# A change to a kernel

A Trainium2 kernel in raw Bass for eight cores. Each change is traced through the code before it is run; then its result is given, and at the end why.

## The inputs

From the reference program:

~~~python
D_MODEL = 1024
BATCH = 16
SEQ = 256
DEPTH = 1
DEC_BATCH = 2
DEC_SEQ = 1024
PAST_LEN = 256
GRID_W = 64
HEAD_DIM = 64
H_A = 8
H_B = 8
KV_B = 2
G_B = H_B // KV_B
W_A = H_A * HEAD_DIM
W_B = H_B * HEAD_DIM
KV_W_B = KV_B * HEAD_DIM
MIX_WIDTH = W_A + W_B
IN_WIDTH = 3 * W_A + W_B + 2 * KV_W_B
NA_ROWS = 8
NA_COLS = 16
SWA_WINDOW = 128
BLOCK = 128
D_FF = 2816
ROPE_THETA = 10000.0
EPS = 1e-6
NEG_INF = -1e30
def setup_inputs(seed: int = 0) -> dict:
    key = jax.random.key(seed)
    ks = jax.random.split(key, 24)
    nrm = lambda k, shape, s: jax.random.normal(k, shape, jnp.float32) * s
    gain = lambda k, shape: 1.0 + 0.01 * jax.random.normal(k, shape, jnp.float32)
    return {
        'x_prompt': nrm(ks[0], (BATCH, SEQ, D_MODEL), 1.0),
        'x_sample': nrm(ks[1], (DEC_BATCH, DEC_SEQ, D_MODEL), 1.0),
        'cache_a_k': nrm(ks[2], (DEC_BATCH, DEPTH, PAST_LEN, H_A, HEAD_DIM), 1.0),
        'cache_a_v': nrm(ks[3], (DEC_BATCH, DEPTH, PAST_LEN, H_A, HEAD_DIM), 1.0),
        'cache_b_k': nrm(ks[4], (DEC_BATCH, DEPTH, PAST_LEN, KV_B, HEAD_DIM), 1.0),
        'cache_b_v': nrm(ks[5], (DEC_BATCH, DEPTH, PAST_LEN, KV_B, HEAD_DIM), 1.0),
        'c': nrm(ks[6], (DEC_BATCH, D_MODEL), 1.0),
        'c_ctx': nrm(ks[7], (D_MODEL,), 1.0),
        'w_mod': nrm(ks[8], (DEPTH, D_MODEL, 6 * D_MODEL), 0.5 * D_MODEL ** -0.5),
        'b_mod': nrm(ks[9], (DEPTH, 6 * D_MODEL), 0.01),
        'g_mix_pre': gain(ks[10], (DEPTH, D_MODEL)),
        'g_mix_post': gain(ks[11], (DEPTH, D_MODEL)),
        'g_ffn_pre': gain(ks[12], (DEPTH, D_MODEL)),
        'g_ffn_post': gain(ks[13], (DEPTH, D_MODEL)),
        'w_in': nrm(ks[14], (DEPTH, D_MODEL, IN_WIDTH), D_MODEL ** -0.5),
        'rpb_a': nrm(ks[15], (DEPTH, H_A, 2 * NA_ROWS - 1, 2 * NA_COLS - 1), 0.1),
        'sink_b': nrm(ks[16], (DEPTH, KV_B, G_B), 0.5),
        'g_grp_a': gain(ks[17], (DEPTH, W_A)),
        'g_grp_b': gain(ks[18], (DEPTH, W_B)),
        'w_out': nrm(ks[19], (DEPTH, MIX_WIDTH, D_MODEL), MIX_WIDTH ** -0.5),
        'w_up': nrm(ks[20], (DEPTH, D_MODEL, 2 * D_FF), D_MODEL ** -0.5),
        'conv_w': nrm(ks[21], (DEPTH, 3, 2 * D_FF), 3 ** -0.5),
        'conv_b': nrm(ks[22], (DEPTH, 2 * D_FF), 0.01),
        'w_down': nrm(ks[23], (DEPTH, D_FF, D_MODEL), D_FF ** -0.5),
    }
~~~

## The kernel

This version passes the check below. Parts that the changes do not touch are left out, as marked.

~~~python
import numpy as np
import concourse.bass as bass
import concourse.mybir as mybir
from concourse.bass_utils import run_bass_kernel_spmd
F32 = mybir.dt.float32
BF16 = mybir.dt.bfloat16
AF = mybir.ActivationFunctionType
ALU = mybir.AluOpType
EPS = 1e-6
NEG = -30000.0
D = 1024
NW = 768
NO = 258
NKB = 514
DFF = 2816
NPAIR = 22
NWU = 14
NH2 = 772
HBW = 1161
SWW = 774
IN_SPECS = [
    ("xp", [512, D]), ("xw", [NW, D]), ("xh", [2, D]),
# ... lines 23 to 29 left out
OUT_SPECS = [
# ... lines 31 to 34 left out
class Sem:
    def __init__(self, nc, name, plan):
        self.h = nc.alloc_semaphore(name)
        self.name = name
        self.plan = plan
        self.n = 0
    def tick(self, key, n=1):
        self.n += n
        self.plan[(self.name, key)] = self.n
        return n
    def at(self, key):
        return self.plan[(self.name, key)] if self.plan["full"] else self.plan.get((self.name, key), 1)
class Eng:
    def __init__(self, e):
        self.e = e
        self.seen = {}
    def wait_ge(self, sem, key):
        v = sem.at(key)
        if self.seen.get(sem.name, 0) < v:
            self.e.wait_ge(sem.h, v)
            self.seen[sem.name] = v
class Arena:
    def __init__(self, nc, lo, hi):
        self.nc, self.pos, self.hi = nc, lo, hi
    def take(self, name, shape, dtype, align=32):
        size = int(np.prod(shape[1:])) * mybir.dt.size(dtype)
        t = self.nc.alloc_sbuf_tensor_at(name, list(shape), dtype, offset=self.pos)
        self.pos += (size + align - 1) // align * align
        assert self.pos <= self.hi, (name, self.pos, self.hi)
        return t
def h2col(t):
    return 128 * t + t // 2 + (1 if t >= 4 else 0)
PAIRS_O = [4, 5, 6, 7, 0, 1, 2, 3]
UNITS_O = [(i, part) for i in PAIRS_O for part in (("c0", "c1", "b1", "b2") if i >= 4 else ("c0", "c1", "u1", "u2", "u3"))]
NUP = 16
def oa_segs(part):
    return {
        "c0": (258, [("C", 0, 0, 258, 0)]),
        "c1": (258, [("C", 1, 0, 258, 0)]),
        "u1": (452, [("W", 0, 0, 129, 0), ("W", 1, 0, 257, 129), ("W", 5, 193, 258, 386), ("W", 5, 0, 1, 451)]),
        "u2": (451, [("W", 2, 0, 258, 0), ("W", 4, 65, 258, 258)]),
        "u3": (258, [("W", 3, 0, 258, 0)]),
        "b1": (388, [("B", 0, 0, 129, 0), ("B", 1, 0, 257, 129), ("X", 0, 0, 258, 386)]),
        "b2": (386, [("B", 2, 1, 258, 0), ("B", 3, 129, 258, 257)]),
    }[part]
def unit_of(u):
    return (u // 8, u % 8, None) if u < NUP else (2,) + UNITS_O[u - NUP]
def first_of_pair(u):
    return u < NUP or unit_of(u)[2] == "c0"
def last_of_pair(u):
    return u < NUP or unit_of(u)[2] in ("b2", "u3")
def pair_no(u):
    return u if u < NUP else NUP + PAIRS_O.index(unit_of(u)[1])
def group_no(n):
    return n // 4
def attn(lo, hi):
    out, late = [], []
    for u in range(lo, hi + 2):
        st = []
        if u < hi:
            st.append(("qk", u))
        if u - 2 >= lo:
            st.append(("pv", u - 2))
            if last_of_pair(u - 2):
                n = pair_no(u - 2)
                st.append(("fin", n))
                if n % 4 == 3:
                    late.append((len(out) + 1, ("gn", n // 4)))
        st += [x for k, x in late if k == len(out)]
        out.append(st)
    out.append([x for k, x in late if k == len(out)])
    return out
def norm(i):
    return [("nq", i), ("nr", i), ("nx", i)]
def schedule():
    s = norm(0) + [("nq", 1), ("nr", 1), ("nx", 1), ("tp", 0)] + norm(2) + [("tp", 1)] + norm(3) + [("tp", 2), ("tp", 3)]
    s += [("cm", 2), ("cm", 3), ("cm", 0), ("cm", 1), ("mod", 0, 0)]
    s += [("kv", t) for t in range(4)] + [("K", t) for t in range(4)]
    for c in range(4):
        s += [("qa", c), ("KT", c)]
    s += [("V", t) for t in range(4)]
    more = {k: [("qb", k)] for k in range(4)}
    for j in range(6):
        for d, x in ((1, ("nq", 4 + j)), (2, ("nr", 4 + j)), (3, ("nx", 4 + j)), (4, ("tp", 4 + j))):
            more.setdefault(j + d, []).insert(0, x)
    more[6].append(("mod", 1, 0))
    more[9].append(("mod", 1, 1))
    wp = [("kaW", c, 0) for c in range(4)] + [("gt", 4)] + [("kaW", c, 1) for c in range(4)] + [("gt", 5)] + [("qaO", c) for c in range(4)]
    wp += [("qbO", c) for c in range(4)] + [("kbW", 0), ("kbW", 1), ("vbW",), ("cm", 6), ("vx",)]
    wp += [("vaW", t) for t in range(3)] + [("cm", 7)] + [("vaW", t) for t in range(3, 6)]
    pa = attn(0, NUP)
    done = 0
    for k, st in enumerate(pa):
        s += st + more.get(k, [])
        if k >= 7:
            upto = (k - 6) * len(wp) // (len(pa) - 7)
            s += wp[done:upto]
            done = upto
    more = {2: [("cm", 8)], 9: [("cm", 9)]}
    for y in range(4):
        k = 4 + 8 * y
        for d, x in ((0, [("wo", y, 0)]), (4, [("wo", y, 1)]), (6, [("rs", y)]), (7, [("res", y), ("nq", 10 + y)]), (9, [("nr", 10 + y)]),
                     (10, [("nx", 10 + y)]), (12, [("t2", y)] + ([("m2P", 0)] if y == 1 else []))):
            more.setdefault(k + d, []).extend(x)
    oa = attn(NUP, NUP + len(UNITS_O))
    for k, st in enumerate(oa[:-1]):
        s += st + more.pop(k, [])
    assert sorted(more) == [len(oa) - 1, len(oa) + 1], more
    s += more[len(oa) - 1] + [("gt", 10)] + more[len(oa) + 1] + [("gt", 11)] + oa[-1] + [("m2P", 1)]
    s += [("wo", 6, 0), ("wo", 6, 1), ("wo", 4, 0), ("wo", 4, 1), ("rs", 6), ("res", 6), ("wo", 5, 0), ("rs", 4), ("res", 4), ("nq", 14), ("wo", 5, 1)]
    s += [("nr", 14), ("nx", 14), ("nq", 15), ("rs", 5), ("nr", 15), ("nx", 15), ("up", 0), ("res", 5), ("t2", 6), ("nq", 16), ("nr", 16), ("nx", 16), ("up", 1), ("t2", 4), ("up", 2), ("t2", 5)]
    return s
SCHED = schedule()
UP_PP = [3, 0, 1, 2]
def bank_table():
    banks, before, owner = {}, {}, {}
    tn = pn = sn = an = 0
    for st in SCHED:
        k = st[0]
        if k in ("nq", "nr", "nx", "mod", "m2P", "rs", "res", "fin"):
            continue
        if k == "cm" and st[1] < 4:
            b = (st[1] % 2,)
        elif k == "KT" or k == "tp" and st[1] < 4:
            b = (2 + tn % 2,)
            tn += 1
        elif k in ("K", "kv", "qa", "V"):
            b = (4 + pn % 4,)
            pn += 1
        elif k in ("qk", "gn"):
            b = (2 * (sn % 2), 2 * (sn % 2) + 1)
            sn += 1
# ... lines 167 to 182 left out
        for x in b:
            p = owner.get(x)
            if p is not None and p not in prev and p != st:
                prev.append(p)
            owner[x] = st
        before[st] = prev
    return banks, before, owner
BANKS, BEFORE, LAST_OWNER = bank_table()
def evict_table():
    ev, n = {}, 0
    for st in SCHED:
        k = st[0]
        if k in ("K", "kv", "qa", "KT", "V", "qb", "tp"):
            ev[st] = "act" if n % 2 else "dve"
            n += 1
        elif k in ("qaO", "kaW", "vbW", "vx", "vaW"):
            ev[st] = "act" if n % 3 == 0 else "dve"
            n += 1
        elif k == "t2":
            ev[st] = "both" if st[1] >= 4 else "act" if st[1] % 2 else "dve"
    return ev
EV = evict_table()
ROPES = [st for st in SCHED if st[0] in ("qbO", "kbW")]
Y_OF_NORM = {10: 0, 11: 1, 12: 2, 13: 3, 14: 6, 15: 4, 16: 5}
NORM_OF_Y = {y: i for i, y in Y_OF_NORM.items()}
def emit(nc, plan):
    di = {n: nc.dram_tensor(n, list(sh), F32, kind="ExternalInput") for n, sh in IN_SPECS}
    do = {n: nc.dram_tensor(n, list(sh), F32, kind="ExternalOutput") for n, sh in OUT_SPECS}
    gscr = nc.dram_tensor("gscr", [2, 2, 2, 512], F32, kind="Internal")
    pp = [nc.alloc_psum_tensor("pp%d" % i, [128, 1024], F32) for i in range(4)]
    ps = [pp[i // 2].ap()[:, 512 * (i % 2):512 * (i % 2) + 512] for i in range(8)]
    psb = [pp[i // 2].ap().bitcast(BF16)[:, 1024 * (i % 2):1024 * (i % 2) + 1024] for i in range(8)]
    pe, act, dve, pool, sp = Eng(nc.tensor), Eng(nc.scalar), Eng(nc.vector), Eng(nc.gpsimd), Eng(nc.sync)
    def sem(name):
        return Sem(nc, name, plan)
    pe_tp, pe_cm, pe_pj, pe_qk, pe_pv, pe_gn, pe_wo, pe_up, pe_down = (
        sem("pe_" + x) for x in ("tp", "cm", "pj", "qk", "pv", "gn", "wo", "up", "down"))
    act_norm, act_ev, act_attn, act_y, act_ffn = (sem("act_" + x) for x in ("norm", "ev", "attn", "y", "ffn"))
    dve_norm, dve_ev, dve_attn, dve_y, dve_ffn = (sem("dve_" + x) for x in ("norm", "ev", "attn", "y", "ffn"))
    pool_cast, pool_rope, pool_sq, pool_gate, pool_halo, pool_a = (sem("pool_" + x) for x in ("cast", "rope", "sq", "gate", "halo", "a"))
    l_id, l_cst, l_rope, l_ckv, l_swm, l_wo, l_wd, l_xh = (sem("l_" + x) for x in ("id", "cst", "rope", "ckv", "swm", "wo", "wd", "xh"))
    l_xp = [sem("l_xp%d" % i) for i in range(4)]
    l_xw = [sem("l_xw%d" % i) for i in range(6)]
    l_wm = [sem("l_wm%d" % i) for i in range(4)]
    l_w = {k: sem("l_w" + k) for k in ("ka", "qa", "va", "kv", "qb")}
    l_hb = [sem("l_hb%d" % i) for i in range(2)]
    l_wu = [sem("l_wu%d" % i) for i in range(NWU)]
    l_bg = [sem("l_bg%d" % i) for i in range(2)]
    l_gate = [sem("l_gate%d" % i) for i in range(2)]
    s_k, s_kv, s_v = sem("s_k"), sem("s_kv"), sem("s_v")
    s_y = sem("s_y")
    s_gate = [sem("s_gate%d" % i) for i in range(2)]
    keep = Arena(nc, 16512, 55936)
    cst = keep.take("cst_s", [128, 304], F32)
    identb = keep.take("identb", [128, 128], BF16)
    ones64 = keep.take("ones64", [128, 64], BF16)
    onesb = keep.take("onesb", [128, 128], BF16)
# ... lines 240 to 242 left out
    AB = keep.take("AB", [128, 2, 2, 16], F32)
# ... lines 244 to 265 left out
    q = Arena(nc, R2, R2 + 23904)
    QT_O = q.take("QT_O", [128, 8, NO], BF16)
    KT_W = q.take("KT_W", [128, 4, NW], BF16)
    KB_W = q.take("KB_W", [128, NKB], BF16, 64)
    V_W = q.take("V_W", [128, 6, 512], BF16)
    V_B = q.take("V_B", [128, 512], BF16)
    V_X = q.take("V_X", [128, 128], BF16)
    KT_C = q.take("KT_C", [128, 5, 256], BF16)
    V_C = q.take("V_C", [128, 2, 640], BF16)
    xs_ = Arena(nc, R2, R2 + 16384)
    xws = [xs_.take("xws%d" % i, [128, D], F32) for i in range(4)]
    a = Arena(nc, R2 + 23904, R2 + 90880)
    PT = [a.take("PT%d" % i, [128, 2, 512], BF16) for i in range(4)]
    k_lo = a.pos
    OT = [a.take("OT%d" % i, [128, 4, NO], F32) for i in range(2)]
    g_ = Arena(nc, k_lo, a.pos)
    graw = g_.take("graw", [2, 2, 512], F32)
    ytmp2 = Arena(nc, k_lo + 4 * NO * 4, a.pos).take("ytmp2", [2, D], F32)
    v_lo = a.pos
    OTnP = a.take("OTnP", [128, 8, 512], BF16)
    rt_lo = a.pos
    OTnO = a.take("OTnO", [128, 8, NO], BF16, 128)
    rt_hi = a.pos
    sq = a.take("sq", [128, 4, NO], BF16, 64)
    Rb = [a.take("Rb%d" % i, [128, NO], F32) for i in range(2)]
    rg = a.take("rg", [128, NO], F32)
    wm = [a.take("wm%d" % i, [128, 8, 512], BF16) for i in range(2)]
# ... lines 293 to 297 left out
    junk = a.take("junk", [128, D], BF16)
    ja_ = Arena(nc, xn_lo - 2048, xn_lo)
    junk_a = ja_.take("junk_a", [128, D], BF16)
# ... lines 301 to 315 left out
    QT_P = p_.take("QT_P", [128, 8, 512], BF16)
    KT_P = p_.take("KT_P", [128, 5, 512], BF16)
    V_P = p_.take("V_P", [128, 4, 640], BF16)
# ... lines 319 to 323 left out
    HB = [hb_.take("HB%d" % i, [128, 2, HBW], BF16) for i in range(2)]
# ... lines 325 to 329 left out
    SWM = sw_.take("SWM", [128, SWW], BF16)
# ... lines 331 to 334 left out
    fy_ = Arena(nc, R2, R2 + 12352)
    fytmp = [fy_.take("fytmp%d" % i, [128, D], F32) for i in range(2)]
    fyjunk = [fy_.take("fyjunk%d" % i, [128, 512], BF16) for i in range(2)]
    cwT = cst[:, 0:132].rearrange("p (c t) -> p c t", t=3)
    cbT = cst[:, 132:176]
    ggT = cst[:, 176:184]
    sinkT = cst[:, 184:188]
    flg = cst[:, 188:190]
    condT = cst[:, 190:206].rearrange("p (k r) -> p k r", r=2)
    gcol = cst[:, 206:238].rearrange("p (w n) -> p w n", w=2)
    bcol = cst[:, 238:302].rearrange("p (w a n) -> p w a n", w=2, a=2)
    def on_act(i):
        return i < 4 or i < 10 and i % 2 == 0 or i > 13
    def norm_rows(i):
        if i < 4:
            return xP[:, i, :], 128
        if i < 10:
            t = i - 4
            return (xO[:, t - 2, :] if t in (2, 3) else xws[t if t < 2 else t - 2][:]), 128
        return y_rows(Y_OF_NORM[i])[0:2]
    def y_rows(y):
        if y < 4:
            return xP[:, y, :], 128, 0
        if y < 6:
            return xO[:, y - 4, :], 128, 1
        return xH[0:2, :], 2, 1
    wup_v = di["w_up"].ap()
    MOD_SLOT = {2: 0, 3: 1, 0: 2, 1: 3}
    def mod_slot(jc):
        return MOD_SLOT[jc] if jc < 4 else jc % 2
    def tensor_program():
        def bank_free(st):
            for p in BEFORE.get(st, []):
                k = p[0]
                if k == "gt" and p[1] >= 10:
                    pe.wait_ge(act_norm, p)
                elif k == "cm" or k == "gt":
                    pe.wait_ge(dve_norm, p)
                elif k in ("qbO", "kbW"):
                    pe.wait_ge(dve_ev, p)
                elif k == "qk":
                    pe.wait_ge(act_attn, ("exp", p[1]))
                elif k == "gn":
                    pe.wait_ge(act_attn, ("gnln", p[1]))
                elif k == "pv":
                    if not (st[0] == "pv" and pair_no(st[1]) == pair_no(p[1])):
                        pe.wait_ge(dve_attn, ("ot", pair_no(p[1])))
                elif k == "wo":
                    pe.wait_ge(dve_y, ("yfree", p[1], p[2]))
                elif EV[p] == "both":
                    pe.wait_ge(act_norm, ("h2O", p[1]))
                    pe.wait_ge(dve_norm, ("h2O", p[1]))
                elif EV[p] == "act":
                    pe.wait_ge(act_ev, p)
                else:
                    pe.wait_ge(dve_ev, p)
        def transposes(st, i):
            p = norm_rows(i)[1]
            pe.wait_ge(l_id, "all")
            if i == 14:
                pe.wait_ge(pool_halo, "xn")
            else:
                pe.wait_ge(dve_norm, ("xn", i))
            for kc in range(8):
                b, o = (BANKS[st][0], kc) if len(BANKS[st]) == 1 else (BANKS[st][kc % 2], kc // 2)
                ins = pe.e.transpose(out=psb[b][:, o * 128:o * 128 + p], in_=xn[i % 2][0:p, kc * 128:(kc + 1) * 128], identity=identb[0:p, 0:p])
            ins.then_inc(pe_tp.h, pe_tp.tick(st))
        def contract(pb, lhsT, rhs, first=None):
            for kc in range(8):
                if first is not None:
                    pe.wait_ge(first[kc], (first[8], kc))
                ins = pe.e.matmul(pb, lhsT=lhsT(kc), rhs=rhs(kc), start=(kc == 0), stop=(kc == 7))
            return ins
        def project(st):
# ... lines 409 to 421 left out
            elif k == "KT":
                pe.wait_ge(pool_cast, ("kv", st[1]))
                pe.wait_ge(pool_cast, ("K", st[1]))
                for c in range(5):
# ... lines 426 to 438 left out
                ts = slice(st[1] * 128, (st[1] + 1) * 128)
                ins = contract(pb[:, 0:512], lambda kc: hT_W[:, kc, ts], lambda kc: w_s["va"][:, kc, :])
            elif k == "vbW":
                for t in range(4):
                    ts = slice(128 + t * 128, 256 + t * 128)
                    ins = contract(pb[:, t * 128:(t + 1) * 128], lambda kc: hT_W[:, kc, ts], lambda kc: w_s["kv"][:, kc, 128:256])
            else:
                ins = contract(pb[0:2, 0:128], lambda kc: hT_W[:, kc, 127:641:513], lambda kc: w_s["kv"][:, kc, 128:256])
            ins.then_inc(pe_pj.h, pe_pj.tick(st))
        def condition(st):
            jc = st[1]
            pe.wait_ge(act_norm, "sT")
            pe.wait_ge(l_wm[mod_slot(jc)], jc)
            for ct in range(4):
                o = (jc % 2) * 8 + ct * 2
                for kc in range(8):
                    ins = pe.e.matmul(ps[BANKS[st][0]][:, o:o + 2], lhsT=wm[mod_slot(jc)][:, kc, ct * 128:(ct + 1) * 128], rhs=sT[:, kc, :],
                                      start=(kc == 0), stop=(kc == 7))
            ins.then_inc(pe_cm.h, pe_cm.tick(st))
        def gate(st):
            jc = st[1]
            pe.wait_ge(l_wm[mod_slot(jc)], jc)
            for kc in range(8):
                ins = pe.e.matmul(ps[BANKS[st][0]][0:2, :], lhsT=sT[:, kc, :], rhs=wm[mod_slot(jc)][:, kc, :], start=(kc == 0), stop=(kc == 7))
            ins.then_inc(pe_cm.h, pe_cm.tick(st))
        def scores(st):
# ... lines 465 to 468 left out
            if s < 2:
                if u == 0:
                    for t in range(4):
                        pe.wait_ge(act_ev if EV[("KT", t)] == "act" else dve_ev, ("KT", t))
                if 4 <= u < 8:
                    pe.wait_ge(act_ev if EV[("qb", i - 4)] == "act" else dve_ev, ("qb", i - 4))
                for k2 in range(2):
                    for p in range(2):
# ... lines 477 to 482 left out
            if u == NUP:
                pe.wait_ge(l_ckv, "all")
                for c in range(4):
                    pe.wait_ge(act_ev if EV[("qaO", c)] == "act" else dve_ev, ("qaO", c))
                    for g in range(2):
                        pe.wait_ge(act_ev if EV[("kaW", c, g)] == "act" else dve_ev, ("kaW", c, g))
                pe.wait_ge(pool_rope, "end")
            if part[0] == "u":
# ... lines 491 to 560 left out
        def up_part(u, lo, hi):
            g, gv = u // 2, u % 2
            pu = pp[UP_PP[u % 4]]
            for kc in range(8):
                ins = pe.e.matmul(pu[:, lo:hi], lhsT=wu[g % NWU][:, kc, gv, :], rhs=h2T[:, kc, lo:hi], start=(kc == 0), stop=(kc == 7))
            return ins
        for st in SCHED:
# ... lines 568 to 634 left out
    def y_banks(y):
        if y < 7:
            return [ps[BANKS[("wo", y, hf)][0]] for hf in range(2)]
        b = 2 * UP_PP[(y - 7) % 4]
        return [ps[b], ps[b + 1]]
# ... lines 640 to 672 left out
    def x_there(eng, y):
        if y == 6:
            eng.wait_ge(pool_halo, "x")
        else:
            eng.wait_ge(dve_y, ("x", y, 1))
    def h2_cols(y, kc):
        st = ("t2", y)
        src = psb[BANKS[st][kc % 2]][:, kc // 2 * 128:kc // 2 * 128 + (2 if y == 6 else 128)]
        return h2T[:, kc, 514:NH2:257] if y == 6 else h2T[:, kc, h2col(y):h2col(y) + 128], src
    def scalar_program():
        def scaled(o, i):
            return act.e.activation(out=o, in_=i, func=AF.Copy, scale=0.125)
        def plain(o, i):
            return act.e.activation(out=o, in_=i, func=AF.Copy)
        def norm_squares(i):
            rows_, p = norm_rows(i)
            sm = smN[0:p, i % 4, :]
            if i < 4:
                act.wait_ge(l_xp[i], "in")
            elif i < 10:
                act.wait_ge(l_xw[i - 4], "in")
            else:
                x_there(act, Y_OF_NORM[i])
            if i >= 4:
                act.wait_ge(dve_norm, ("xn", i - 4))
            act.e.activation(out=(junk_a if i < 10 else junk)[0:p, :], in_=rows_, func=AF.Square, accum_out=sm[:, 0:1]).then_inc(act_norm.h, act_norm.tick(("ssq", i)))
        def norm_root(i):
            p = norm_rows(i)[1]
            sm = smN[0:p, i % 4, :]
            act.wait_ge(dve_norm, "eps")
            act.wait_ge(act_norm if on_act(i) else dve_norm, ("ssq", i))
            if not on_act(i):
                act.wait_ge(dve_norm, ("xn", i - 4))
            act.e.activation(out=sm[:, 1:2], in_=sm[:, 0:1], func=AF.Ln, scale=1.0 / D, bias=epsb[0:p, 0:1]).then_inc(act_norm.h, act_norm.tick(("ln", i)))
            act.wait_ge(act_norm, ("ln", i))
            act.e.activation(out=sm[:, 1:2], in_=sm[:, 1:2], func=AF.Exp, scale=-0.5).then_inc(act_norm.h, act_norm.tick(("rstd", i)))
        def post_squares(y, hf, pe_sem, junk_):
            p = 2 if y == 6 else 128
            act.wait_ge(pe_sem, (y, hf))
            x_there(act, PRIOR[y])
            if y in (4, 5):
                act.wait_ge(act_y, ("ysq", {4: 6, 5: 4}[y], hf))
            act.e.activation(out=junk_[hf][0:p, :], in_=y_banks(y)[hf][0:p, :], func=AF.Square,
                             accum_out=smY[0:p, y % 4, hf:hf + 1]).then_inc(act_y.h, act_y.tick(("ysq", y, hf)))
        def post_rstd(y):
            sm = smY[0:2 if y == 6 else 128, y % 4, :]
            act.wait_ge(dve_y, ("half", y))
            if y < 4:
                act.wait_ge(dve_y, ("ysq", y, 1))
            else:
                act.wait_ge(act_y, ("ysq", y, 1))
            act.e.activation(out=sm[:, 3:4], in_=sm[:, 1:2], func=AF.Ln, scale=1.0 / D, bias=sm[:, 2:3]).then_inc(act_y.h, act_y.tick(("yln", y)))
            act.wait_ge(act_y, ("yln", y))
            act.e.activation(out=sm[:, 3:4], in_=sm[:, 3:4], func=AF.Exp, scale=-0.5).then_inc(act_y.h, act_y.tick(("yrs", y)))
        for t in (1, 3):
            act.e.dma_start(out=xP[:, t, :], in_=di["xp"].ap()[t * 128:(t + 1) * 128, :]).then_inc(l_xp[t].h, l_xp[t].tick("in", 16))
        act.wait_ge(l_cst, "all")
        act.e.activation(out=sT[:], in_=condT, func=AF.Silu).then_inc(act_norm.h, act_norm.tick("sT"))
        act.e.activation(out=esT[:], in_=sinkT, func=AF.Exp).then_inc(act_norm.h, act_norm.tick("es"))
        for st in SCHED:
            k = st[0]
            if k == "nq":
                if on_act(st[1]):
                    norm_squares(st[1])
            elif k == "nr":
                norm_root(st[1])
            elif k == "rs":
                post_rstd(st[1])
            elif EV.get(st) == "act":
                evict(act, st, scaled, plain).then_inc(act_ev.h, act_ev.tick(st))
            elif k == "qk":
                u = st[1]
                width = 512 if u < NUP else oa_segs(unit_of(u)[2])[0]
                act.wait_ge(pe_qk, u)
                if u >= 4:
                    act.wait_ge(pe_pv, u - 4)
                src = pp[BANKS[st][0] // 2].ap().rearrange("p (h n) -> p h n", h=2)[:, :, 0:width]
                act.e.activation(out=PT[u % 4][:, :, 0:width], in_=src, func=AF.Exp).then_inc(act_attn.h, act_attn.tick(("exp", u)))
            elif k == "fin":
                n = st[1]
# ... lines 753 to 760 left out
                R = Rb[n % 2][:, 0:w]
                if n >= 2:
                    act.wait_ge(dve_attn, ("ot", n - 2))
                if i >= 4:
                    act.wait_ge(act_norm, "es")
                    ins = act.e.activation(out=R, in_=sums, func=AF.Ln, bias=esT[:, i - 4:i - 3])
                else:
                    ins = act.e.activation(out=R, in_=sums, func=AF.Ln)
                ins.then_inc(act_attn.h, act_attn.tick(("rln", n)))
                act.wait_ge(act_attn, ("rln", n))
                act.e.activation(out=R, in_=R, func=AF.Exp, scale=-1.0).then_inc(act_attn.h, act_attn.tick(("r", n)))
            elif k == "gn":
                g = st[1]
# ... lines 774 to 779 left out
                act.wait_ge(act_attn, ("gnln", g))
                act.e.activation(out=rg[:, 0:w], in_=rg[:, 0:w], func=AF.Exp, scale=-0.5).then_inc(act_attn.h, act_attn.tick(("rg", g)))
            elif k == "wo":
                if st[1] >= 4:
                    post_squares(st[1], st[2], pe_wo, yjunk)
            elif k == "gt" and st[1] >= 10:
                act.wait_ge(pe_cm, st)
                act.e.activation(out=graw[:, st[1] % 2, :], in_=ps[BANKS[st][0]][0:2, :], func=AF.Copy).then_inc(act_norm.h, act_norm.tick(st))
            elif k == "t2" and st[1] >= 4:
                y = st[1]
                act.wait_ge(pe_tp, st)
                act.wait_ge(dve_norm, "AB1")
                for kc in range(1, 8, 2):
                    dst, src = h2_cols(y, kc)
                    ins = act.e.activation(out=dst, in_=src, func=AF.Identity, bias=AB[:, 1, 1, 2 * kc + 1:2 * kc + 2], scale=AB[:, 1, 0, 2 * kc + 1:2 * kc + 2])
                ins.then_inc(act_norm.h, act_norm.tick(("h2O", y)))
        for g in range(NPAIR):
            for gv in range(2):
# ... lines 798 to 803 left out
            act.wait_ge(dve_ffn, ("taps", 2 * g))
            act.e.activation(out=ta[g % 2][0][:], in_=ta[g % 2][0][:], func=AF.Silu).then_inc(act_ffn.h, act_ffn.tick(("silu", g)))
        for d in range(6):
            for hf in range(2):
                post_squares(7 + d, hf, pe_down, fyjunk)
            post_rstd(7 + d)
    PRIOR = {4: 0, 5: 1, 6: 2, 7: 3, 8: 4, 9: 5, 10: 6, 11: 7, 12: 8}
    assert all(y - PRIOR[y] == 4 for y in PRIOR)
    def vector_program():
        def scaled(o, i):
            return dve.e.tensor_scalar_mul(out=o, in0=i, scalar1=0.125)
        def plain(o, i):
            return dve.e.tensor_copy(out=o, in_=i)
        def norm_squares(i):
            rows_, p = norm_rows(i)
            if i >= 10:
                dve.wait_ge(pool_rope, "end")
                dve.wait_ge(dve_y, ("x", Y_OF_NORM[i], 1))
            else:
                dve.wait_ge(l_xw[i - 4], "in")
            dve.wait_ge(act_norm, ("rstd", i - 4))
            dve.e.scalar_tensor_tensor(out=junk[0:p, :], in0=rows_, scalar=1.0, in1=rows_, op0=ALU.mult, op1=ALU.mult,
                                       accum_out=smN[0:p, i % 4, 0:1]).then_inc(dve_norm.h, dve_norm.tick(("ssq", i)))
        def norm_scale(i):
            rows_, p = norm_rows(i)
            dve.wait_ge(act_norm, ("rstd", i))
            if i >= 2:
                dve.wait_ge(pe_tp, ("tp", i - 2) if i - 2 < 10 else ("t2", Y_OF_NORM[i - 2]))
            dve.e.tensor_scalar_mul(out=xn[i % 2][0:p, :], in0=rows_, scalar1=smN[0:p, i % 4, 1:2]).then_inc(dve_norm.h, dve_norm.tick(("xn", i)))
        def modulate(dst, w, kc, rr):
            return dve.e.tensor_scalar(out=dst, in0=dst, scalar1=AB[:, w, 0, 2 * kc + rr:2 * kc + rr + 1],
                                       scalar2=AB[:, w, 1, 2 * kc + rr:2 * kc + rr + 1], op0=ALU.mult, op1=ALU.add)
        def scales(w):
            dve.wait_ge(dve_norm, ("cm", 6 * w + 3))
            dve.e.scalar_tensor_tensor(out=AB[:, w, 0, :], in0=AB[:, w, 0, :], scalar=1.0, in1=gcol[:, w, :],
                                       op0=ALU.add, op1=ALU.mult).then_inc(dve_norm.h, dve_norm.tick("AB%d" % w))
        def post_gate(y, hf, yt):
            p, rr = (y_rows(y) if y < 7 else y_rows(y - 7))[1:3]
# ... lines 842 to 845 left out
            if y < 4:
# ... lines 847 to 853 left out
                if hf == 0:
                    half()
                dve.e.tensor_tensor(out=yt[0:p, sl], in0=yt[0:p, sl], in1=Gbc[0:p, rr, sl], op=ALU.mult).then_inc(dve_y.h, dve_y.tick(("yst", y) if hf else ("yst0", y)))
                return
            dve.wait_ge(act_y, ("ysq", y, hf))
            if hf == 0:
                half()
            dve.wait_ge(l_gate[which], "all")
            dve.e.tensor_tensor(out=yt[0:p, sl], in0=bank, in1=Gbc[0:p, rr, sl], op=ALU.mult).then_inc(dve_y.h, dve_y.tick(("yst", y) if hf else ("yst0", y)))
            plan[("dve_y", ("yfree", y, hf))] = dve_y.n
        def post_add(y, yt):
            rows_, p = y_rows(y if y < 7 else y - 7)[0:2]
            dve.wait_ge(act_y, ("yrs", y))
            dve.wait_ge(dve_y, ("yst", y))
            for h in range(2):
                sl = slice(h * 512, (h + 1) * 512)
                dve.e.scalar_tensor_tensor(out=rows_[:, sl], in0=yt[0:p, sl], scalar=smY[0:p, y % 4, 3:4], in1=rows_[:, sl],
                                           op0=ALU.mult, op1=ALU.add).then_inc(dve_y.h, dve_y.tick(("x", y, h)))
        dve.e.memset(ones64[:], 1.0)
        dve.e.memset(onesb[:], 1.0)
        dve.e.memset(V_X[:], 0.0)
        dve.e.memset(epsb[:], EPS).then_inc(dve_norm.h, dve_norm.tick("eps"))
        for st in SCHED:
            k = st[0]
            if k == "nq":
                if not on_act(st[1]):
                    norm_squares(st[1])
            elif k == "nx":
                if st[1] != 14:
                    norm_scale(st[1])
            elif EV.get(st) == "dve":
                if k == "vx":
                    dve.wait_ge(dve_norm, "eps")
                evict(dve, st, scaled, plain).then_inc(dve_ev.h, dve_ev.tick(st))
            elif k == "cm":
                jc = st[1]
                w, ab = jc // 6, 0 if jc % 6 >= 2 else 1
                o = (jc % 2) * 8
                dve.wait_ge(l_cst, "all")
                dve.wait_ge(pe_cm, st)
                dve.e.tensor_tensor(out=AB[:, w, ab, o:o + 8], in0=ps[BANKS[st][0]][:, o:o + 8], in1=bcol[:, w, ab, o:o + 8],
                                    op=ALU.add).then_inc(dve_norm.h, dve_norm.tick(st))
                if jc % 6 == 3:
                    scales(w)
            elif k == "mod":
                if st[1] == 0:
                    dve.wait_ge(dve_norm, ("cm", 1))
                    dve.wait_ge(dve_norm, "AB0")
                    for t in range(4):
                        dve.wait_ge(act_ev if EV[("tp", t)] == "act" else dve_ev, ("tp", t))
                    for kc in range(8):
                        modulate(hT_P[:, kc, :], 0, kc, 0).then_inc(dve_norm.h, dve_norm.tick(("hP", kc)))
                else:
                    g = st[2]
                    for t in range(4 + 3 * g, 7 + 3 * g):
                        dve.wait_ge(act_ev if EV[("tp", t)] == "act" else dve_ev, ("tp", t))
                    for kc in range(8):
                        modulate(hT_W[:, kc, 384 * g:384 * g + 384], 0, kc, 1).then_inc(dve_norm.h, dve_norm.tick(("hW%d" % g, kc)))
            elif k == "gt" and st[1] < 6:
# ... lines 913 to 919 left out
                dve.e.tensor_tensor(out=bg[w][:, hf, 0, :], in0=bg[w][:, hf, 0, :], in1=bg[w][:, hf, 1, :],
                                    op=ALU.mult).then_inc(dve_norm.h, dve_norm.tick(("gate", jc)))
            elif k in ("qbO", "kbW"):
                r = ROPES.index(st)
# ... lines 924 to 927 left out
                if r == 0:
                    dve.wait_ge(s_kv, "all")
                    dve.wait_ge(pool_cast, ("kv", 3))
                if r >= 2:
                    dve.wait_ge(pool_rope, r - 2)
# ... lines 933 to 970 left out
            elif k == "m2P":
                p = st[1]
                dve.wait_ge(dve_norm, "AB1")
                dve.wait_ge(dve_norm, ("cm", 7))
                for t in (2 * p, 2 * p + 1):
                    dve.wait_ge(act_ev if EV[("t2", t)] == "act" else dve_ev, ("t2", t))
# ... lines 977 to 980 left out
            elif k == "t2" and st[1] >= 4:
# ... lines 982 to 988 left out
                if y == 4:
                    dve.wait_ge(act_norm, ("h2O", 6))
                    dve.wait_ge(dve_norm, ("h2O", 6))
                    dve.e.tensor_scalar_mul(out=h2T[:, :, 514:515], in0=h2T[:, :, 514:515], scalar1=flg[:, 0:1])
                    dve.e.tensor_scalar_mul(out=h2T[:, :, NH2 - 1:NH2], in0=h2T[:, :, NH2 - 1:NH2], scalar1=flg[:, 1:2]).then_inc(dve_norm.h, dve_norm.tick("ends"))
                plan[("dve_norm", "h2O")] = dve_norm.n
        for u in range(2 * NPAIR):
# ... lines 996 to 998 left out
            dve.e.scalar_tensor_tensor(out=t_[:, 1:NH2], in0=pu[:, 0:NH2 - 1], scalar=cwT[:, ch, 0:1], in1=t_[:, 1:NH2],
                                       op0=ALU.mult, op1=ALU.add).then_inc(dve_ffn.h, dve_ffn.tick(("left", u)))
            dve.wait_ge(dve_ffn, ("left", u))
            dve.e.scalar_tensor_tensor(out=t_[:, 0:NH2 - 1], in0=pu[:, 1:NH2], scalar=cwT[:, ch, 2:3], in1=t_[:, 0:NH2 - 1],
                                       op0=ALU.mult, op1=ALU.add).then_inc(dve_ffn.h, dve_ffn.tick(("taps", u)))
        for d in range(6):
            for hf in range(2):
                post_gate(7 + d, hf, fytmp[d % 2])
            post_add(7 + d, fytmp[d % 2])
    def gpsimd_program():
        def rows_4k(t, n):
            return t[:].rearrange("p (k j) n -> p k (j n)", j=n)
        def load_mod(jc):
            slot = mod_slot(jc)
            pool.e.dma_start(out=rows_4k(wm[slot], 2), in_=di["w_mod"].ap()[jc].rearrange("k p n -> p k n")).then_inc(l_wm[slot].h, l_wm[slot].tick(jc, 16))
        def load_w(k, src):
            pool.e.dma_start(out=rows_4k(w_s[k], 4 if k == "kv" else 2), in_=src.rearrange("k p n -> p k n")).then_inc(l_w[k].h, l_w[k].tick("all", 16))
        def load_hb(i):
            pool.e.dma_start(out=HB[i % 2][:].rearrange("p h n -> p (h n)"), in_=di["nabias"].ap()[i]).then_inc(l_hb[i % 2].h, l_hb[i % 2].tick(i, 16))
        def load_up(g):
            pool.e.dma_start(out=wu[g % NWU][:].rearrange("p k v n -> p (k v n)"), in_=wup_v[g]).then_inc(l_wu[g % NWU].h, l_wu[g % NWU].tick(g, 16))
        def load_down(k):
            pool.e.dma_start(out=wd[:, 2 * k:2 * k + 2, :].rearrange("p g n -> p (g n)"), in_=di["w_down"].ap()[k]).then_inc(l_wd.h, l_wd.tick("all", 16))
        pool.e.dma_start(out=identb[:], in_=di["ident"].ap()).then_inc(l_id.h, l_id.tick("all", 16))
        for jc in (2, 3, 0, 1):
            load_mod(jc)
        load_w("kv", di["w_kv"].ap())
        load_w("ka", di["w_a"].ap()[0])
        load_w("qa", di["w_a"].ap()[1])
        load_w("va", di["w_a"].ap()[2])
        load_w("qb", di["w_qb"].ap())
        for t in range(6):
            pool.e.dma_start(out=xO[:, t - 2, :] if t in (2, 3) else xws[t if t < 2 else t - 2][:],
                             in_=di["xw"].ap()[t * 128:(t + 1) * 128, :]).then_inc(l_xw[t].h, l_xw[t].tick("in", 16))
        for jc in (4, 5):
            pool.wait_ge(pe_cm, ("cm", jc - 2))
            load_mod(jc)
        pool.e.dma_start(out=KT_C[:].rearrange("p c n -> p (c n)"), in_=di["ckt"].ap().rearrange("p c n -> p (c n)")).then_inc(l_ckv.h, l_ckv.tick("k", 16))
        pool.e.dma_start(out=V_C[:].rearrange("p c n -> p (c n)"), in_=di["cv"].ap().rearrange("p c n -> p (c n)")).then_inc(l_ckv.h, l_ckv.tick("all", 16))
        nwu = 0
        for st in SCHED:
# ... lines 1040 to 1052 left out
            elif st == ("qaO", 3):
                pool.wait_ge(pe_pj, st)
                pool.e.dma_start(out=wo[:], in_=di["w_out"].ap().rearrange("c p n -> p c n")).then_inc(l_wo.h, l_wo.tick("all", 16))
            elif st == ("qk", 0):
                pool.wait_ge(pe_pj, ("KT", 3))
                pool.e.dma_start(out=SWM[:], in_=di["swmask"].ap()).then_inc(l_swm.h, l_swm.tick("all", 16))
            elif k == "qk" and st[1] >= NUP and unit_of(st[1])[1:] in ((0, "u3"), (1, "u3")):
                pool.wait_ge(pe_qk, st[1])
# ... lines 1061 to 1093 left out
            elif k == "gt" and st[1] >= 10:
                hf = st[1] % 2
                pool.wait_ge(l_bg[1], "all")
                pool.wait_ge(act_norm, st)
                pool.e.tensor_tensor(out=graw[:, hf, :], in0=graw[:, hf, :], in1=bg[1][:, hf, 0, :], op=ALU.add).then_inc(pool_gate.h, pool_gate.tick(("sum", st[1])))
                pool.wait_ge(pool_gate, ("sum", st[1]))
                pool.e.tensor_tensor(out=bg[1][:, hf, 0, :], in0=graw[:, hf, :], in1=bg[1][:, hf, 1, :], op=ALU.mult).then_inc(pool_gate.h, pool_gate.tick(("gate", st[1])))
            elif st == ("res", 6):
                pool.wait_ge(l_xh, "in")
# ... lines 1103 to 1107 left out
            elif st == ("nx", 14):
                pool.wait_ge(pool_halo, "x")
                pool.wait_ge(act_norm, ("rstd", 14))
                pool.wait_ge(pe_tp, ("t2", Y_OF_NORM[12]))
                pool.e.tensor_scalar_mul(out=xn[0][0:2, :], in0=xH[:], scalar1=smN[0:2, 14 % 4, 1:2]).then_inc(pool_halo.h, pool_halo.tick("xn"))
# ... lines 1113 to 1119 left out
        for g in range(NPAIR):
            pool.wait_ge(act_ffn, ("silu", g))
            pool.wait_ge(dve_ffn, ("taps", 2 * g + 1))
            pool.e.tensor_tensor(out=aT[:, g, :], in0=ta[g % 2][0][:], in1=ta[g % 2][1][:], op=ALU.mult).then_inc(pool_a.h, pool_a.tick(g))
            if g + NWU < NPAIR:
                pool.wait_ge(pe_up, 2 * g + 1)
                load_up(g + NWU)
            if 1 <= g < 12:
                load_down(g - 1)
    LAST_PROJ = [st for st in SCHED if st[0] in ("qaO", "kaW", "qbO", "kbW", "vbW", "vx", "vaW")][-1]
    def sync_program():
        def load_x(dst, src, sem_):
            sp.e.dma_start(out=dst, in_=src).then_inc(sem_.h, sem_.tick("in", 16))
        sp.e.dma_start(out=cst[:], in_=di["cst"].ap()).then_inc(l_cst.h, l_cst.tick("all", 16))
        for t in (0, 2):
            load_x(xP[:, t, :], di["xp"].ap()[t * 128:(t + 1) * 128, :], l_xp[t])
        sp.e.dma_start(out=bg[0][:].rearrange("r h b n -> r (h b n)"), in_=di["gateb"].ap()[0]).then_inc(l_bg[0].h, l_bg[0].tick("all", 16))
        load_x(xH[:], di["xh"].ap(), l_xh)
        for st in SCHED:
            k = st[0]
            if k in ("K", "V"):
                ts = slice(st[1] * 128, (st[1] + 1) * 128)
                sp.wait_ge(act_ev if EV[st] == "act" else dve_ev, st)
                if k == "K":
                    sp.e.dma_start(out=do["nak"].ap()[ts, :], in_=stg_k[:, st[1], :]).then_inc(s_k.h, s_k.tick("all", 16))
                else:
                    sp.e.dma_start(out=do["nav"].ap()[ts, :], in_=stg_v[:, st[1], :]).then_inc(s_v.h, s_v.tick("all", 16))
                if st == ("V", 3):
                    for t in range(4):
                        ts = slice(t * 128, (t + 1) * 128)
                        sp.wait_ge(act_ev if EV[("kv", t)] == "act" else dve_ev, ("kv", t))
                        sp.e.dma_start(out=do["nbk"].ap()[ts, :], in_=stg_kv[:, t, 0:128]).then_inc(s_kv.h, s_kv.tick(("k", t), 16))
                        sp.e.dma_start(out=do["nbv"].ap()[ts, :], in_=stg_kv[:, t, 128:256]).then_inc(s_kv.h, s_kv.tick("all", 16))
            elif st == ("mod", 1, 1):
                sp.wait_ge(pe_tp, ("tp", 9))
                sp.wait_ge(dve_norm, ("ssq", 9))
                sp.e.dma_start(out=rope_q[:].rearrange("p t n -> p (t n)"), in_=di["ropeq"].ap()).then_inc(l_rope.h, l_rope.tick("q", 16))
                sp.e.dma_start(out=rope_k[:].rearrange("p t n -> p (t n)"), in_=di["ropek"].ap()).then_inc(l_rope.h, l_rope.tick("all", 16))
            elif k == "gt":
                w = st[1] // 6
                sp.wait_ge(dve_norm if w == 0 else pool_gate, ("gate", st[1]))
                if st[1] % 2:
                    sp.e.dma_start(out=gscr.ap()[w], in_=bg[w][:, :, 0, :]).then_inc(s_gate[w].h, s_gate[w].tick("all", 16))
                    if w == 1:
                        for y in (6, 4, 5):
                            sp.wait_ge(dve_y, ("yst", y))
                    sp.wait_ge(s_gate[w], "all")
                    sp.e.dma_start(out=Gbc[:].rearrange("p r n -> p (r n)"), in_=bass.AP(gscr, w * 2048, [[0, 128], [1, 2048]])).then_inc(l_gate[w].h, l_gate[w].tick("all", 16))
            elif st == ("qk", NUP + len(UNITS_O) - 1):
                sp.wait_ge(pe_qk, st[1])
                sp.e.dma_start(out=bg[1][:].rearrange("r h b n -> r (h b n)"), in_=di["gateb"].ap()[1]).then_inc(l_bg[1].h, l_bg[1].tick("all", 16))
        for d in range(6):
            x_ap = y_rows(d)[0]
            dst = do["y_p"].ap()[d * 128:(d + 1) * 128, :] if d < 4 else do["y_s"].ap()[(d - 4) * 128:(d - 3) * 128, :]
            for hf in range(2):
                sl = slice(hf * 512, (hf + 1) * 512)
                sp.wait_ge(dve_y, ("x", 7 + d, hf))
                sp.e.dma_start(out=dst[:, sl], in_=x_ap[:, sl]).then_inc(s_y.h, s_y.tick(d, 16))
        sp.wait_ge(s_y, 5)
    tensor_program()
    scalar_program()
# ... lines 1181 to 1183 left out
def build_program():
    plan = {"full": False}
    emit(bass.Bass("TRN2", target_bir_lowering=False), plan)
    plan["full"] = True
    nc = bass.Bass("TRN2", target_bir_lowering=False)
    emit(nc, plan)
    return nc
def _window(j):
    if j in (1, 2):
        rows = [4 * j - 4 + k for k in range(12)]
    elif j == 0:
        rows = [4, 5, 6, 7, 0, 1, 2, 3, 4, 5, 6, 7]
    else:
        rows = [8, 9, 10, 11, 12, 13, 14, 15, 8, 9, 10, 11]
    win = np.concatenate([64 * r + np.arange(64) for r in rows])
    if j >= 2:
        win[752:768] = 64 * (4 * j - 5) + np.arange(48, 64)
    return win
# ... lines 1202 to 1238 left out
def _rope(pos):
    inv = (1.0 / (10000.0 ** (np.arange(16, dtype=np.float32) / 16))).astype(np.float32)
    cos = np.zeros((64, len(pos)), np.float32)
    sin = np.zeros((64, len(pos)), np.float32)
    for d in range(64):
        ang = ((pos // 64 if d < 32 else pos % 64).astype(np.float32) * inv[d % 16]).astype(np.float32)
        cos[d] = np.cos(ang)
        sin[d] = np.sin(ang) * (-1.0 if d % 32 < 16 else 1.0)
    return np.stack([np.concatenate([cos, cos], 0), np.concatenate([sin, sin], 0)], 1)
_CACHE = {}
def kernel(x_prompt, x_sample, cache_a_k, cache_a_v, cache_b_k, cache_b_v, c, c_ctx,
# ... lines 1250 to 1285 left out
    for core in range(8):
# ... lines 1287 to 1315 left out
    res = run_bass_kernel_spmd(nc, in_maps, core_ids=list(range(8)))
    R = res.results
# ... lines 1318 to 1326 left out
~~~

## The check

Each version is built for the chip and then run in the instruction-level simulator with its race detector on. The run must end, and the outputs must be finite and agree with the reference within bounds. A version can fail by a data race, a semaphore race, a deadlock, NaN or inf, wrong values, a read of memory that it has not written, or a refusal by the build. The simulator fills memory that was never written with NaN and refuses most reads of bytes that still belong to an earlier tile.

## Change 1, to the kernel above

~~~diff
--- before.py
+++ after.py
@@ -107,7 +107,7 @@
 def norm(i):
     return [("nq", i), ("nr", i), ("nx", i)]
 def schedule():
-    s = norm(0) + [("nq", 1), ("nr", 1), ("nx", 1), ("tp", 0)] + norm(2) + [("tp", 1)] + norm(3) + [("tp", 2), ("tp", 3)]
+    s = norm(0) + [("nq", 1), ("nr", 1), ("nx", 1), ("tp", 0)] + norm(2) + [("tp", 1)] + norm(3) + [("tp", 2), ("wc", 2), ("tp", 3)]
     s += [("cm", 2), ("cm", 3), ("cm", 0), ("cm", 1), ("mod", 0, 0)]
     s += [("kv", t) for t in range(4)] + [("K", t) for t in range(4)]
     for c in range(4):
@@ -119,8 +119,10 @@
             more.setdefault(j + d, []).insert(0, x)
     more[6].append(("mod", 1, 0))
     more[9].append(("mod", 1, 1))
-    wp = [("kaW", c, 0) for c in range(4)] + [("gt", 4)] + [("kaW", c, 1) for c in range(4)] + [("gt", 5)] + [("qaO", c) for c in range(4)]
-    wp += [("qbO", c) for c in range(4)] + [("kbW", 0), ("kbW", 1), ("vbW",), ("cm", 6), ("vx",)]
+    wp = [("kaW", c, 0) for c in range(4)] + [("gt", 4)] + [("kaW", c, 1) for c in range(4)] + [("gt", 5)]
+    for x in (("qbO", 0), ("qbO", 1), ("kbW", 0), ("kbW", 1)):
+        wp += [x, ("qaO", sum(y[0] == "qaO" for y in wp))]
+    wp += [("qbO", 2), ("vbW",), ("qbO", 3), ("cm", 6), ("vx",)]
     wp += [("vaW", t) for t in range(3)] + [("cm", 7)] + [("vaW", t) for t in range(3, 6)]
     pa = attn(0, NUP)
     done = 0
@@ -151,7 +153,7 @@
     tn = pn = sn = an = 0
     for st in SCHED:
         k = st[0]
-        if k in ("nq", "nr", "nx", "mod", "m2P", "rs", "res", "fin"):
+        if k in ("nq", "nr", "nx", "mod", "m2P", "rs", "res", "fin", "wc"):
             continue
         if k == "cm" and st[1] < 4:
             b = (st[1] % 2,)
@@ -192,7 +194,9 @@
     ev, n = {}, 0
     for st in SCHED:
         k = st[0]
-        if k in ("K", "kv", "qa", "KT", "V", "qb", "tp"):
+        if k == "qb":
+            ev[st] = "dve"
+        elif k in ("K", "kv", "qa", "KT", "V", "tp"):
             ev[st] = "act" if n % 2 else "dve"
             n += 1
         elif k in ("qaO", "kaW", "vbW", "vx", "vaW"):
@@ -224,6 +228,7 @@
     l_xp = [sem("l_xp%d" % i) for i in range(4)]
     l_xw = [sem("l_xw%d" % i) for i in range(6)]
     l_wm = [sem("l_wm%d" % i) for i in range(4)]
+    l_wst = [sem("l_wst%d" % i) for i in range(2)]
     l_w = {k: sem("l_w" + k) for k in ("ka", "qa", "va", "kv", "qb")}
     l_hb = [sem("l_hb%d" % i) for i in range(2)]
     l_wu = [sem("l_wu%d" % i) for i in range(NWU)]
@@ -275,6 +280,7 @@
     xs_ = Arena(nc, R2, R2 + 16384)
     xws = [xs_.take("xws%d" % i, [128, D], F32) for i in range(4)]
     a = Arena(nc, R2 + 23904, R2 + 90880)
+    wst = Arena(nc, a.pos, a.pos + 16384).take("wst", [128, 4, 1024], F32)
     PT = [a.take("PT%d" % i, [128, 2, 512], BF16) for i in range(4)]
     k_lo = a.pos
     OT = [a.take("OT%d" % i, [128, 4, NO], F32) for i in range(2)]
@@ -344,7 +350,7 @@
     gcol = cst[:, 206:238].rearrange("p (w n) -> p w n", w=2)
     bcol = cst[:, 238:302].rearrange("p (w a n) -> p w a n", w=2, a=2)
     def on_act(i):
-        return i < 4 or i < 10 and i % 2 == 0 or i > 13
+        return i < 4 or i > 13
     def norm_rows(i):
         if i < 4:
             return xP[:, i, :], 128
@@ -362,6 +368,10 @@
     MOD_SLOT = {2: 0, 3: 1, 0: 2, 1: 3}
     def mod_slot(jc):
         return MOD_SLOT[jc] if jc < 4 else jc % 2
+    def load_first(eng, h):
+        eng.e.dma_start(out=wst[:, 2 * h:2 * h + 2, :], in_=di["w_mod"].ap()[2, 2 * h:2 * h + 2].rearrange("k p n -> p k n")).then_inc(l_wst[h].h, l_wst[h].tick("all", 16))
+    def first_rows(n):
+        return wm[mod_slot(2)][:, 2 * n:2 * n + 2, :].rearrange("p j n -> p (j n)")
     def tensor_program():
         def bank_free(st):
             for p in BEFORE.get(st, []):
@@ -448,7 +458,11 @@
         def condition(st):
             jc = st[1]
             pe.wait_ge(act_norm, "sT")
-            pe.wait_ge(l_wm[mod_slot(jc)], jc)
+            if jc == 2:
+                pe.wait_ge(act_norm, "wc")
+                pe.wait_ge(dve_norm, "wc")
+            else:
+                pe.wait_ge(l_wm[mod_slot(jc)], jc)
             for ct in range(4):
                 o = (jc % 2) * 8 + ct * 2
                 for kc in range(8):
@@ -726,6 +740,7 @@
             act.e.activation(out=sm[:, 3:4], in_=sm[:, 3:4], func=AF.Exp, scale=-0.5).then_inc(act_y.h, act_y.tick(("yrs", y)))
         for t in (1, 3):
             act.e.dma_start(out=xP[:, t, :], in_=di["xp"].ap()[t * 128:(t + 1) * 128, :]).then_inc(l_xp[t].h, l_xp[t].tick("in", 16))
+        load_first(act, 1)
         act.wait_ge(l_cst, "all")
         act.e.activation(out=sT[:], in_=condT, func=AF.Silu).then_inc(act_norm.h, act_norm.tick("sT"))
         act.e.activation(out=esT[:], in_=sinkT, func=AF.Exp).then_inc(act_norm.h, act_norm.tick("es"))
@@ -736,6 +751,11 @@
                     norm_squares(st[1])
             elif k == "nr":
                 norm_root(st[1])
+            elif k == "wc":
+                act.wait_ge(l_wst[1], "all")
+                for n in (2, 3):
+                    ins = act.e.activation(out=first_rows(n), in_=wst[:, n, :], func=AF.Copy)
+                ins.then_inc(act_norm.h, act_norm.tick("wc"))
             elif k == "rs":
                 post_rstd(st[1])
             elif EV.get(st) == "act":
@@ -822,7 +842,9 @@
             else:
                 dve.wait_ge(l_xw[i - 4], "in")
             dve.wait_ge(act_norm, ("rstd", i - 4))
-            dve.e.scalar_tensor_tensor(out=junk[0:p, :], in0=rows_, scalar=1.0, in1=rows_, op0=ALU.mult, op1=ALU.mult,
+            if 6 <= i < 10:
+                dve.wait_ge(dve_norm, ("ssq", i - 2))
+            dve.e.scalar_tensor_tensor(out=(junk_a if i < 10 and i % 2 == 0 else junk)[0:p, :], in0=rows_, scalar=1.0, in1=rows_, op0=ALU.mult, op1=ALU.mult,
                                        accum_out=smN[0:p, i % 4, 0:1]).then_inc(dve_norm.h, dve_norm.tick(("ssq", i)))
         def norm_scale(i):
             rows_, p = norm_rows(i)
@@ -881,6 +903,11 @@
             elif k == "nx":
                 if st[1] != 14:
                     norm_scale(st[1])
+            elif k == "wc":
+                dve.wait_ge(l_wst[0], "all")
+                for n in (0, 1):
+                    ins = dve.e.tensor_copy(out=first_rows(n), in_=wst[:, n, :])
+                ins.then_inc(dve_norm.h, dve_norm.tick("wc"))
             elif EV.get(st) == "dve":
                 if k == "vx":
                     dve.wait_ge(dve_norm, "eps")
@@ -1020,7 +1047,7 @@
         def load_down(k):
             pool.e.dma_start(out=wd[:, 2 * k:2 * k + 2, :].rearrange("p g n -> p (g n)"), in_=di["w_down"].ap()[k]).then_inc(l_wd.h, l_wd.tick("all", 16))
         pool.e.dma_start(out=identb[:], in_=di["ident"].ap()).then_inc(l_id.h, l_id.tick("all", 16))
-        for jc in (2, 3, 0, 1):
+        for jc in (3, 0, 1):
             load_mod(jc)
         load_w("kv", di["w_kv"].ap())
         load_w("ka", di["w_a"].ap()[0])
@@ -1133,6 +1160,7 @@
         sp.e.dma_start(out=cst[:], in_=di["cst"].ap()).then_inc(l_cst.h, l_cst.tick("all", 16))
         for t in (0, 2):
             load_x(xP[:, t, :], di["xp"].ap()[t * 128:(t + 1) * 128, :], l_xp[t])
+        load_first(sp, 0)
         sp.e.dma_start(out=bg[0][:].rearrange("r h b n -> r (h b n)"), in_=di["gateb"].ap()[0]).then_inc(l_bg[0].h, l_bg[0].tick("all", 16))
         load_x(xH[:], di["xh"].ap(), l_xh)
         for st in SCHED:
~~~

### Trace

1. The hunks, in order.
 - `schedule`: a new stage `("wc", 2)` sits between `("tp", 2)` and `("tp", 3)`. The `wp` list interleaves qbO, kbW and qaO.
 - `bank_table`: `wc` owns no bank.
 - `evict_table`: every `qb` goes to `dve` and no longer steps `n`.
 - New semaphores `l_wst[0..1]`; new tile `wst`, [128, 4, 1024] F32, over the start of arena `a`.
 - `on_act` drops i = 4, 6, 8.
 - `load_first` and `first_rows` are new. `condition(2)` waits for the two `wc` ticks instead of `l_wm[0]`.
 - Scalar and vector programs gain `wc`. Vector `norm_squares` picks `junk_a` or `junk` and gains a wait.
 - Pool no longer loads jc = 2; the sync and scalar queues load its halves.

2. Shapes of the new load. `load_mod` moves `w_mod[jc]` as "k p n -> p k n" into `rows_4k(wm, 2)`, which is [128, 4, 1024], so `w_mod[2, 2h:2h+2]` is [2, 128, 1024]. It lands in `wst[:, 2h:2h+2, :]`, [128, 2, 1024]. Both sides are F32; the Trainium skill's DMA page ties a casting DMA to the GpSimd queue, and no cast happens here. `first_rows(n)` is wm[0][:, 2n:2n+2, :], 2 x 512 = 1024 columns, the same order that the old casting DMA gave. n = 0, 1 come from vector and n = 2, 3 from scalar, so all eight k rows are written. Legal and complete.

3. Who writes `wst` before it is read? Half 0 is issued by sync and waited by vector through `l_wst[0]` at 16. Half 1 is issued by scalar before its first wait and waited through `l_wst[1]` at 16. One DMA per semaphore, so no other increment can meet either wait.

4. Does `wst` overlap live bytes? It covers 16384 bytes from R2 + 23904. PT takes 4 x 2048 = 8192, then OT 2 x 4128 = 8256, so `wst` lies on PT and all but 64 bytes of OT. The q arena sums to 4128 + 6144 + 1088 + 6144 + 1024 + 256 + 2560 + 2560 = 23904 and ends where `wst` starts; `xws` ends at R2 + 16384. The cache loads and x loads miss it. The staging tiles' placement is left out, though `k_lo` suggests one on OT.

5. Could a later writer (a `K` eviction, or `exp` into PT) overtake the `wc` reads? PE's `("cm", 2)` waits for both `wc` ticks. Vector's `mod 0` waits for cm 1 and AB0, hence for PE's cm 2 and for both readers. kv, K, qa and qk 0 need `hT_P` from that modulate. Every projection's output therefore follows the reads, whichever engine evicts it. Closed by `pe.wait_ge(act_norm, "wc")` and its `dve_norm` twin.

6. Two copies, one increment on the last: the Trainium skill calls the ScalarE and VectorE queues strict FIFO, and engine-attached increments fire on completion. The two copies write disjoint rows, and the increment sits on the later one, so PE starts after both.

7. `wm[0]` reuse and the semaphore count. The jc = 2 tick on `l_wm[0]` is gone, so jc = 4 is now the first, at 16, and the plan recomputes the rest. Pool's `load_mod(4)` still waits for `pe_cm ("cm", 2)`, which follows the copies and the matmuls reading them. PE has no leftover wait for jc = 2. Closed.

8. Can `wc` deadlock? Scalar reaches it after nr 3 and the tp 1 eviction; vector after nx 3 and the tp 2 eviction. Each waits only for a DMA issued early on another stream or at its own queue's head. PE's tp 3 needs `xn` 3, ticked before vector's `wc`. No cycle. The dispatch in the left-out part of the tensor loop cannot be checked; `BEFORE.get` gives an empty list for the stage.

9. Norms 4 to 9 on vector. First trip, i = 4: writes `junk_a`, last written by scalar's squares of rows 3. The quoted wait is only `("rstd", 0)`, which looks too early. Vector has already run nx 3, whose `act_norm ("rstd", 3)` follows ssq 3 on scalar. Ordered.

10. Middle trip, i = 6 in slot k = 3: `junk_a` again, guarded by `dve.wait_ge(dve_norm, ("ssq", 4))` from k = 1. i = 7 on `junk` waits for ssq 5. Last trip, i = 9 waits for ssq 7. `smN` slot i % 4: column 0 waits for rstd i − 4, column 1 is guarded in `norm_root` by `("xn", i - 4)` for rows not on scalar. Scalar reads the sum after `dve_norm ("ssq", i)`, so the accumulator value crosses engines under a semaphore.

11. Later users of `junk_a`: scalar's `nr 8` waits for vector's ssq 8, so any later scalar write there is ordered. Sync's rope loads wait for tp 9 and ssq 9; tp 9 follows xn 9, rstd 9 and, in scalar order, rstd 8. i = 10 on `junk` follows nx 9, which waited for rstd 9 and thus ssq 9.

12. Eviction routing. Before the first `qb`, 4 + 4 + 4 + 8 + 4 = 24 entries are counted, unchanged. tp 4 to 9 then alternate dve, act. `bank_free`, `scores` and both `mod 1` halves look the engine up in `EV`, so the shift follows through.

13. The `wp` order: qbO 0, qaO 0, qbO 1, qaO 1, kbW 0, qaO 2, kbW 1, qaO 3, qbO 2, vbW, qbO 3, cm 6, vx. The sum is evaluated before each append and gives 0, 1, 2, 3. Length stays 30; `len(pa)` is 19, so `upto` is 2, 5, 7, 10, 12 at k = 7 to 11. qbO 0, index 10, moves up to k = 11, after `mod 1 1` at k = 9, where sync issues the rope tables.

14. Is `wo` now loaded too soon? Pool loads it after `pe_pj ("qaO", 3)`, and qbO 2 and 3 still read `w_s["qb"]`, `vbW` and `vx` still read `kv`. In the earlier order all qbO, kbW and vbW came after that load as well, so its bytes already had to be clear of those weights. The last uses of ka and qa still come no later than qaO 3 itself. Closed.

15. Rope buffers use `r = ROPES.index(st)`, rebuilt from SCHED, with `pool_rope, r - 2` guarding reuse. The last rope stage is now qbO 3 rather than kbW 1. Whether `pool_rope "end"` follows the list or a fixed stage lies in left-out lines; the verdict does not rest on it.

16. Weighing: no printed line shows a fault. The riskiest new access is the F32 staging on PT and OT, closed by PE's two `wc` waits before cm 2; next is vector's `junk_a`, closed by rstd 3 and the ssq i − 2 wait. The rope end mark remains the unseen risk. The forecast is a pass.

Verdict before the run: it passes the check (chance of passing: 82 in 100).

### Result

The version passed the check. It also gave the right result on a Trainium2 chip.

## Why change 1 passed

A near version failed with a data race:

~~~text
RaceCondition: Single-core race (core 0)
WRITE(junk_114) without proper synchronization with prior op WRITE(junk_114) which is DVE instruction #37, but this WRITE is only synchronized with DVE instructions through #35.
Prior Instruction I-3768 : DVE TensorScalarPtr out=[dt.bfloat16@junk_114_set:[[1024, 128], [1, 1024]], dt.float32@smN_51_set:[[16, 128], [1, 1]]] in=[dt.float32@xws0_87_set:[[1024, 128], [1, 1024]], 1, dt.float32@xws0_87_set:[[1024, 128], [1, 1024]]] op0=AluOpType.mult reverse0=False op1=AluOpType.mult reverse1=False apply_transpose=False is_tensor_scalar_addr=False is_scalar_tensor_tensor=True is_tensor_tensor_scan=False negate_second_output=False  update:S[dve_norm]++1
[cut]
~~~

From that version to this one:

~~~diff
--- before.py
+++ after.py
@@ -843,5 +843,7 @@
                 dve.wait_ge(l_xw[i - 4], "in")
             dve.wait_ge(act_norm, ("rstd", i - 4))
-            dve.e.scalar_tensor_tensor(out=junk[0:p, :], in0=rows_, scalar=1.0, in1=rows_, op0=ALU.mult, op1=ALU.mult,
+            if 6 <= i < 10:
+                dve.wait_ge(dve_norm, ("ssq", i - 2))
+            dve.e.scalar_tensor_tensor(out=(junk_a if i < 10 and i % 2 == 0 else junk)[0:p, :], in0=rows_, scalar=1.0, in1=rows_, op0=ALU.mult, op1=ALU.mult,
                                        accum_out=smN[0:p, i % 4, 0:1]).then_inc(dve_norm.h, dve_norm.tick(("ssq", i)))
         def norm_scale(i):
~~~

The easiest place to break is the scratch output of the vector engine's squares, since rows 4 to 9 now all run there. Row 4 is squared at k = 1, row 5 at k = 2, and row 6 at k = 3. Because `insert(0, x)` puts `nq` first, `nx` 4 follows both `nq` 5 and `nq` 6. For row 5 the printed waits are `l_xw[1]` and rstd 1, and neither implies ssq 4.

The near version wrote `junk` for every row that vector squares. Its message names a prior DVE write of `junk` that reads `xws0`. That is row 4, the only vector row in that slot. The later write is likely row 5's; the message does not name its input. Writer and writer are on one engine, and the checker counted synchronisation only through #35 against #37. The rule, that program order alone does not order two such writes, comes from the message.

Here `junk_a if i < 10 and i % 2 == 0 else junk` puts rows 4 and 5 in different buffers, and `dve.wait_ge(dve_norm, ("ssq", i - 2))` orders 6 after 4, 7 after 5, 8 after 6 and 9 after 7. Row 4's own write of `junk_a` follows scalar's row 3 through `nx` 3, which waited for rstd 3.

Before the change, scalar took the even rows with `junk_a`, so rows 4 and 5 already had separate buffers.

The trace in hindsight. The forecast was right. Steps 9 and 10 decided it: rstd 3 for row 4, then ssq 4, 5 and 7 for rows 6, 7 and 9. There is a gap: step 10 goes from row 4 to row 6 and never states the pair 4 and 5, the one the near version likely failed on; it is closed by the two buffers. Step 16 ranked this area second, behind the `wst` overlay.

Steps 8, 14 and 15 leaned on left-out lines: the tensor dispatch, the `wo` bytes and the `pool_rope` end mark. The pass settles these for this schedule in the simulator, and the chip run gave right values. Whether the ssq wait is needed once the buffers alternate is not run.

To carry over. When work moves to another engine, list every write to its throwaway output buffers in the new queue order, and check that each rewrite either has its own buffer or comes after a wait or an explicit drain from which the earlier write's completion follows, directly or through another engine, even on the same engine.
